# A change to a kernel

A Trainium2 kernel in raw Bass. Each change is traced through the code before it is run; then its result is given, and at the end why.

## The inputs

From the reference program:

~~~python
D_MODEL = 1024
BATCH = 1
SEQ = 512
DEPTH = 1
D_MIX = D_MODEL
ATTN_HEAD_DIM = 64
ATTN_HEADS = (D_MIX // 2) // ATTN_HEAD_DIM
ATTN_KV_HEADS = 2
ATTN_WIDTH = ATTN_HEADS * ATTN_HEAD_DIM
ATTN_KV_WIDTH = ATTN_KV_HEADS * ATTN_HEAD_DIM
WINDOW = 128
BLOCK = 128
ROPE_THETA = 10000.0
GLA_HEADS = 4
GLA_WIDTH = D_MIX - ATTN_WIDTH
GLA_DV = GLA_WIDTH // GLA_HEADS
GLA_DK = GLA_DV // 2
GLA_QK_WIDTH = GLA_HEADS * GLA_DK
GLA_GATE_RANK = 16
GLA_GATE_TAU = 16.0
GLA_CHUNK = 64
D_FF = 2816
PLE_DIM = 256
EPS = 1e-6
IN_SIZES = (ATTN_WIDTH, ATTN_KV_WIDTH, ATTN_KV_WIDTH,
            GLA_QK_WIDTH, GLA_QK_WIDTH, GLA_WIDTH, GLA_GATE_RANK, GLA_WIDTH)
D_IN = sum(IN_SIZES)
DEPTH_2 = 2
MEM_LEN = 256
BLOCK_Q = 128
CONV_W = 3
CONV_CH = D_MODEL // 2
DIFF_HEADS = 4
DIFF_HEAD_DIM = 64
DIFF_V_DIM = 2 * DIFF_HEAD_DIM
DIFF_QK = DIFF_HEADS * 2 * DIFF_HEAD_DIM
DIFF_WIDTH = DIFF_HEADS * DIFF_V_DIM
EVEN_IN = 3 * CONV_CH + 2 * DIFF_QK + DIFF_WIDTH
SB_HEADS = 16
def setup_inputs(seed=0):
    out = dict(first_inputs(seed))
    for name, value in second_inputs(seed + 1).items():
        if name != "x":
            out[name + "_2"] = value
    return out
def setup_inputs(seed=0):
    import zlib
    import numpy as np
    out = dict(_drawn_inputs(seed))
    spreads = {}
    factors = {'q_norm': 8.0,
     'k_norm': 7.386,
     'attn_sinks': 8.0,
     'ple_gate_norm': 4.704,
     'norm_xattn_2': 8.0,
     'norm_mem_2': 8.0,
     'norm_ffn_2': 3.997,
     'even_q_gain_2': 7.149,
     'even_k_gain_2': 7.4,
     'even_subln_2': 6.174,
     'x_q_gain_2': 8.0,
     'x_k_gain_2': 8.0}
    for name, (base, spread) in spreads.items():
        noise = np.random.default_rng([zlib.crc32(name.encode()), seed]).standard_normal(out[name].shape)
        drawn = base * np.exp(spread * noise) if base else spread * noise
        out[name] = __import__('jax').numpy.asarray(drawn.astype(out[name].dtype))
    for name, factor in factors.items():
        out[name] = (out[name] * factor).astype(out[name].dtype)
    return out
~~~

## The kernel

This version passes the check below. Parts that the changes do not touch are left out, as marked.

~~~python
from contextlib import ExitStack
import concourse.bass as bass
import numpy as np
from concourse import mybir
P = 128
SEQ = 512
D = 1024
KT = D // P
DFF = 2816
FT = DFF // P
EPS = 1e-6
NEG = -1e30
TILES = 16
SLAB = TILES * P
# ... lines 15 to 23 left out
MLP_SLABS = sum(GROUPS) + DOWN * len(GROUPS)
MIX1_SLABS = 10
# ... lines 26 to 28 left out
ODD_SLABS = 12
CROSS_SLABS = 12
AT_MLP1 = 0
AT_MIX1 = AT_MLP1 + MLP_SLABS
# ... lines 33 to 38 left out
AT_ODD = AT_CONV0 + MLP_SLABS
# ... lines 40 to 43 left out
TRI = 10 * P
# ... lines 45 to 55 left out
SQUARES_MIX1 = 4 + 1 + 4
# ... lines 57 to 68 left out
    at, ends, i = {}, {}, 0
# ... lines 70 to 83 left out
    at, out = 0, {}
# ... lines 85 to 97 left out
    def done(self, sem):
        k = sem.name
        self.n[k] = self.n.get(k, 0) + 1
        self.eng.wait_ge(sem, self.i * self.per.get(k, 0) + self.n[k])
# ... lines 102 to 109 left out
def build(nc, wstream, gains, conv_w, lam_in, base, rope, later, gla_masks, alibi, gate_up,
          x_in, p_in, mem_in, out):
    ctx = ExitStack()
    with ctx:
        def sb(name, shape, dt=FP32, scope=ctx):
            return scope.enter_context(nc.sbuf_tensor(name, shape, dt))
        def sem(name):
            return ctx.enter_context(nc.semaphore(name))
        with ExitStack() as s:
            od_s = sb("od_s", [P, 2, TRI], FP32, s)
        with ExitStack() as s:
            od_lo = sb("od_lo", [P, 2, TRI], FP32R, s)
            od_hi = sb("od_hi", [P, 2, TRI], FP32R, s)
        op_hi = sb("op_hi", [P, KT, SEQ], FP32R)
        op_lo = sb("op_lo", [P, KT, SEQ], FP32R)
        w_hi = sb("w_hi", [P, 4, SLAB], FP32R)
        w_lo = sb("w_lo", [P, 4, SLAB], FP32R)
        with ExitStack() as s:
# ... lines 128 to 133 stand in the diff
                rank_parts = sb("rank_parts", [3 * RANK, SEQ], FP32R, t)
                m1_glr = sb("m1_glr", [P, NB, 3, RANK], FP32, t)
            m1_gk = sb("m1_gk", [P, 2, SEQ], FP32, s)
            m1_gv = sb("m1_gv", [P, NB, SEQ], FP32, s)
            with ExitStack() as t:
                mix_hi = sb("mix_hi", [P, 2, SEQ], FP32R, t)
                mix_lo = sb("mix_lo", [P, 2, SEQ], FP32R, t)
            m1_gog = sb("m1_gog", [P, 4, SEQ], FP32, s)
            m1_b = sb("m1_b", [P, 2, SEQ], FP32, s)
            m1_la = sb("m1_la", [P, 2, SEQ], FP32, s)
        with ExitStack() as s:
            pl_g = sb("pl_g", [P, 2, SEQ], FP32, s)
        with ExitStack() as s:
# ... lines 147 to 150 left out
        with ExitStack() as s:
            cr_q = sb("cr_q", [P, KT, SEQ], FP32, s)
            with ExitStack() as t:
                cr_m = sb("cr_m", [P, KT, MEM], FP32, t)
            with ExitStack() as t:
# ... lines 156 to 160 left out
        with ExitStack() as s:
# ... lines 162 to 165 left out
        w_raw = sb("w_raw", [P, 2, SLAB])
# ... lines 167 to 169 left out
        with ExitStack() as s:
            od_s_even = sb("od_s_even", [P, 2, FAR], FP32, s)
        with ExitStack() as s:
            od_lo_even = sb("od_lo_even", [P, 2, FAR], FP32R, s)
        sq = sb("sq", [P, 2, SEQ])
# ... lines 175 to 180 stand in the diff
        rs_col = sb("rs_col", [P, 8])
        with ExitStack() as s:
            od_hi_even = sb("od_hi_even", [P, 2, FAR], FP32R, s)
        sums = sb("sums", [P, SEQ])
        with ExitStack() as s:
            sums_hi = sb("sums_hi", [P, SEQ], FP32R, s)
        tmp = sb("tmp", [P, SEQ])
        ident_r = sb("ident_r", [P, P], FP32R)
        sums_r = sb("sums_r", [P, 2, P], FP32R)
        ones_r, halves_r = sums_r[:, 0, :], sums_r[:, 1, :]
        ones, halves = ones_r.bitcast(FP32), halves_r.bitcast(FP32)
        neg_sinks = sb("neg_sinks", [P, 8])
        def gcol(name, k=0, n=1):
            return g_sb[:, GAIN[name] + k:GAIN[name] + k + n]
        with ExitStack() as s:
            sil = sb("sil", [P, 2, SEQ], FP32, s)
            with ExitStack() as t:
# ... lines 198 to 204 left out
        with ExitStack() as s:
            m1_q = sb("m1_q", [P, 4, SEQ], FP32, s)
            gl_end = sb("gl_end", [P, 2, NB], FP32, s)
            with ExitStack() as t:
# ... lines 209 to 215 left out
            with ExitStack() as t:
# ... lines 217 to 222 left out
        with ExitStack() as s:
            ev_c = sb("ev_c", [P, SEQ], FP32, s)
            with ExitStack() as t:
# ... lines 226 to 232 left out
        with ExitStack() as s:
# ... lines 234 to 236 left out
        with ExitStack() as s:
# ... lines 238 to 240 left out
            od_a = sb("od_a", [P, 2, TRI], FP32, s)
        ps = ctx.enter_context(nc.psum_tensor("ps", [P, 8, SEQ], FP32))
        w_landed = [sem(f"w_landed{i}") for i in range(2)]
# ... lines 244 to 249 stand in the diff
        w_ready = sem("w_ready")
        slab_done = sem("slab_done")
# ... lines 252 to 258 left out
        op_ready = sem("op_ready")
# ... lines 260 to 265 left out
        xsq_used = sem("xsq_used")
# ... lines 267 to 275 left out
        rs_used = sem("rs_used")
        v_step = sem("v_step")
# ... lines 278 to 334 left out
        aux = {k: sem("landed_" + k) for k in
               ["m1_c", "gup", "gl_mask", "p", "bias", "lam", "mem0", "mem1", "taps0", "taps1", "od_mask"]}
        out_written = sem("out_written")
# ... lines 338 to 344 stand in the diff
            if AT_MIX1 + MIX1_SLABS <= c < AT_MIX1 + MIX1_SLABS + DOWN:
                return [5, 0, 2, 5][c - AT_MIX1 - MIX1_SLABS]
            if AT_EVEN + EVEN_FIRST <= c < AT_EVEN + EVEN_SLABS:
# ... lines 348 to 358 left out
        def piece_of_slab(tile, q):
            n = KT // PIECES * P
            return tile.rearrange("p (j q n) -> p j q n", j=2, q=PIECES, n=n)[:, :, q, :]
# ... lines 362 to 368 left out
        def sums_parts():
            return sums_hi[:], sums_lo[:]
        def even_parts(i):
# ... lines 372 to 377 stand in the diff
            return query_hi[:, h % 2, :], query_lo[:, h % 2, :]
        def gl_raw(bp):
            return ps[:, 4 + 2 * bp:6 + 2 * bp, :].rearrange("p c (a n) -> p (c a) n", n=P)
# ... lines 381 to 392 left out
        def query_bank(job):
            return 6 + job % 2
        def unit_bank(u):
            return [4, 6, pair_of(AT_ODD + ODD_SLABS - 2)][u]
        def unit_z(u):
            return ps[:, unit_bank(u):unit_bank(u) + 2, 0:UNIT_COLUMNS[u]]
        def stick_bank(t):
# ... lines 400 to 405 stand in the diff
                tiles = (od_s, od_hi, od_lo)
            return [tile[:, :, at:at + w] for tile in tiles]
        def head_sums():
            return ps[:, 4:6, 256:512]
        def spread(ap, n):
            return ap.unsqueeze(1).to_broadcast([ap.shape[0], n, ap.shape[1]])
# ... lines 412 to 417 stand in the diff
                sp.dma_start(piece_of_slab(w_raw[:, 0, :], q), piece_of_slab(wstream[0], q)
                             ).then_inc(piece_landed[0][q], 16)
                sp.dma_start(x[:, 2 * q:2 * q + 2, :].rearrange("p k n -> p (k n)"),
                             x_in[:, 2 * q * SEQ:(2 * q + 2) * SEQ]).then_inc(x_landed[q], 16)
            for q in range(PIECES):
                sp.dma_start(piece_of_slab(w_raw[:, 1, :], q), piece_of_slab(wstream[1], q)
                             ).then_inc(piece_landed[1][q], 16)
            sp.dma_start(base_in[:, 0:3 * P], base).then_inc(base_landed, 16)
            pairs = (SLABS - 2) // 2
            with sp.Fori(0, pairs) as i:
                for c in range(2):
                    sp.wait_ge(w_ready, 2 * i + (c + 1))
                    sp.dma_start(w_raw[:, c, :],
                                 wstream[bass.ds(2 * i + (c + 2), 1)].rearrange("a p n -> (a p) n")
                                 ).then_inc(w_landed[c], 16)
            for s in range(2 + 2 * pairs, SLABS):
                sp.wait_ge(w_ready, s - 1)
                sp.dma_start(w_raw[:, s % 2, :], wstream[s]).then_inc(w_landed[s % 2], 16)
            for d in range(DOWN - 1):
                sp.wait_ge(acc_free, SLABS - DOWN + d + 3)
                sp.dma_start(out[:, 2 * d * SEQ:(2 * d + 2) * SEQ],
                             x[:, 2 * d:2 * d + 2, :].rearrange("p k n -> p (k n)")).then_inc(out_written, 16)
            for j in range(2):
                k = KT - 2 + j
                if j:
                    sp.wait_ge(acc_free, SLABS + 2)
                else:
                    sp.wait_ge(half_kept, 1)
                sp.dma_start(out[:, k * SEQ:(k + 1) * SEQ], x[:, k, :]).then_inc(out_written, 16)
            sp.wait_ge(out_written, 16 * (DOWN + 1))
        @block.gpsimd
        def _(pool):
            for t in range(5):
                pool.wait_ge(rs_used, t + 1)
# ... lines 452 to 457 left out
        def _(pe):
# ... lines 459 to 464 left out
            def to_features(c, off=0, hi=op_hi, lo=op_lo, kt=KT, cols=SEQ, wait=None, last=False,
# ... lines 466 to 485 left out
                mm.then_inc(slab_done, 1)
            def to_positions(c, cols=256, beside={}):
# ... lines 488 to 490 left out
                for r in range(NB):
# ... lines 492 to 497 left out
                    if r == NB - 1:
                        mm.then_inc(slab_done, 1)
                    if r in beside:
                        beside[r]()
            def sum_squares(tiles, mat=ones, cols=SEQ, bank=None):
                if n["job"] >= 2:
                    pe.wait_ge(rs_ready, n["job"] - 1)
                bank = JOB_BANKS[n["job"] % 2] if bank is None else bank
                for k in range(tiles):
                    pe.wait_ge(sq_ready, n["sq"] + 1)
                    mm_(ps[:, bank, 0:cols], mat, sq[:, n["sq"] % 2, 0:cols],
                        start=(k == 0), stop=(k == tiles - 1)).then_inc(sq_summed, 1)
                    n["sq"] += 1
                n["job"] += 1
            def sum_cut(mat, parts, bank, count=1, cols=SEQ):
                n["cut"] += 1
                pe.wait_ge(sq_cut, n["cut"])
                if n["job"] >= 2:
                    pe.wait_ge(rs_ready, n["job"] - 1)
                for i, part in enumerate(parts):
                    mm = mm_(ps[:, bank, 0:cols], mat, part, start=(i == 0), stop=(i == 1))
                mm.then_inc(sq_summed, count)
                n["sq"] += count
                n["job"] += 1
            def sum_rows(cols=SEQ, in_parts=True):
# ... lines 523 to 525 left out
                if n["job"]:
                    pe.wait_ge(rs_ready, n["job"])
# ... lines 528 to 541 left out
            def sum_pair():
                pe.wait_ge(rs_ready, n["job"] - 1)
# ... lines 544 to 549 left out
            def by_halves(c, kt, half, hi=h_hi, lo=h_lo, last=False):
                start_slab(c)
                for j in range(2):
# ... lines 553 to 559 left out
                    mm.then_inc(slab_done if j else half, 1)
            def embeddings(c):
                start_slab(c)
                pe.wait_ge(p_cut, 2)
                for o in range(KT):
# ... lines 565 to 571 left out
                    mm.then_inc(emb_done if o < KT - 1 else slab_done, 1)
            def mlp(at, emb=False):
# ... lines 574 to 586 left out
                up(at, wait=(op_ready, n["op"]), pieces=(at == 0))
# ... lines 588 to 605 left out
            def project(at, memory=False, first=0):
                for d in range(first, DOWN):
                    to_features(at + d, wait=(op_ready, n["op"]) if d == 0 else None, last=(d == DOWN - 1))
# ... lines 609 to 611 left out
            def quarter_features(c, q, halves_first=False):
                if q == 0:
                    start_slab(c)
                j, upper = (q % 2, q // 2) if halves_first else (q // 2, q % 2)
# ... lines 616 to 622 left out
                if q == 3:
                    mm.then_inc(slab_done, 1)
            def eighth_features(c, e):
# ... lines 626 to 633 left out
                if e == 7:
                    mm.then_inc(slab_done, 1)
            def eighth_positions(c, e):
# ... lines 637 to 647 left out
                if e == 7:
                    mm.then_inc(slab_done, 1)
            def attention(slabs, items, score_parts, p_blocks, outputs, turn_banks, between, scored=None, late=()):
                i0, N, T = n["it"], len(items), len(turn_banks)
                pe.wait_ge(rs_used, n["job"])
                for i in range(N + 3):
                    if i < N:
# ... lines 655 to 659 left out
                        for o, l, r, _ in parts:
                            mm_(o, l, r, start=True, stop=False, skip_group_check=True)
                        for o, _, _, bias in parts:
# ... lines 663 to 675 left out
                    if i >= 3:
                        pe.wait_ge(pt_copied, i0 + i - 2)
                        outputs(i0 + i - 3, *items[i - 3])
# ... lines 679 to 687 stand in the diff
            to_features(c + 1, between=sum_rows, between_at=0)
            for t in range(2):
                sum_cut(halves_r, mix_parts(t), JOB_BANKS[n["job"] % 2])
            to_features(c + 2, js=(0,))
            for t in range(2):
                sum_cut(halves_r, mix_parts(t), JOB_BANKS[n["job"] % 2])
            to_positions(c + 3, P + RANK)
            sum_cut(halves_r, mix_parts(0), JOB_BANKS[n["job"] % 2])
# ... lines 696 to 710 left out
            def slide_scores(i, t, b):
                lo = max(b - 1, 0) * P
                w = (b + 1) * P - lo
                return [(ps[:, 4 + 2 * (i % 2) + j, 0:w], m1_q[64 * j:64 * j + 64, t, b * P:(b + 1) * P],
                         m1_k[64 * j:64 * j + 64, lo:(b + 1) * P], m1_band[:, 2 * P - w:2 * P]) for j in range(2)]
            def slide_between(i):
                if i // 8 == 1:
                    eighth_positions(AT_MIX1 + MIX1_FIRST + 1, i % 8)
                else:
                    eighth_features(AT_MIX1 + MIX1_FIRST + i // 8, i % 8)
# ... lines 721 to 760 left out
            def gl_fill(e):
                if e == 24:
                    pe.wait_ge(slide_copied, 4)
                eighth_features(AT_MIX1 + MIX1_FIRST + e // 8, e % 8)
# ... lines 765 to 784 left out
            pe.wait_ge(acc_free, AT_MIX1 + MIX1_SLABS + 2)
# ... lines 786 to 792 left out
            for bp in range(2):
                pe.wait_ge(gl_c_ready, 2 * (LEVELS - MASKED) + bp + 1)
                for j in range(2):
                    for b in range(2):
                        for t in range(2):
                            h, blk = 2 * t + j, 2 * bp + b
                            mm = mm_(ps[:, h, blk * P:(blk + 1) * P], m1_gv[:, blk, h * P:(h + 1) * P],
# ... lines 800 to 812 stand in the diff
                        mm_(o, w_hi[:, c % 4, w], op_hi[:, k, :], start=(k == 0), stop=False)
                        mm_(o, w_hi[:, c % 4, w], op_lo[:, k, :], start=False, stop=False)
                        mm = mm_(o, w_lo[:, c % 4, w], op_hi[:, k, :], start=False, stop=(k == KT - 1))
                if upper:
# ... lines 817 to 827 stand in the diff
                to_features(c + d, last=(d == DOWN - 1))
            n["op"] += KT
            mlp(AT_MLP2, True)
            to_features(AT_PLE, wait=(op_ready, n["op"]))
# ... lines 832 to 836 left out
            for d in range(4):
                to_features(c + d, wait=(op_ready, n["op"]) if d == 0 else None,
                            between=sum_rows if d == 1 else None)
                if d:
                    for t in range(2):
                        sum_cut(halves_r, even_parts(t), JOB_BANKS[n["job"] % 2])
            to_positions(c + 4)
            for t in range(2):
                sum_cut(halves_r, even_parts(t), JOB_BANKS[n["job"] % 2])
# ... lines 846 to 864 left out
            def out_tile(c, k, first=False, last=False):
                pe.wait_ge(op_ready, n["op"] + DIFF_OPERANDS.index(k) + 1)
# ... lines 867 to 871 left out
                if last:
                    mm.then_inc(slab_done, 1)
            def head_sum(h):
                pe.wait_ge(sq_ready, n["sq"] + 1)
                for j in range(2):
                    mm = mm_(head_sums()[:, j, :], ones, sq[:, n["sq"] % 2, j * 256:(j + 1) * 256],
                             start=True, stop=True, skip_group_check=True)
                mm.then_inc(sq_summed, 1)
                n["sq"] += 1
                n["job"] += 1
            def diff_scored(i):
                if i in (8, 12):
                    head_sum(i // 4 - 2)
                elif i in (10, 14):
                    pe.wait_ge(rs_ready, n["job"])
# ... lines 887 to 919 left out
            def cross(at, layer):
# ... lines 921 to 923 left out
                def project_keys(h):
                    c = at + KEY_SLABS[h]
                    if h >= 2:
                        pe.wait_ge(rs_ready, n["job"] - (h == 3))
# ... lines 928 to 941 left out
                    mm.then_inc(slab_done, 1)
                def project_values(h, rows=(0, 1)):
                    c = at + VALUE_SLABS[h]
                    if rows[0] == 0:
                        if h == 2:
                            pe.wait_ge(rs_ready, n["job"] - 1)
# ... lines 948 to 959 left out
                    if rows[-1] == 1:
                        mm.then_inc(slab_done, 1)
                def out_part(j, tiles):
                    c = at + CROSS_SLABS
                    for k in tiles:
                        pe.wait_ge(op_ready, n["op"] + k + 1)
# ... lines 966 to 969 left out
                    if j and tiles[-1] == KT - 1:
                        mm.then_inc(slab_done, 1)
# ... lines 972 to 974 left out
                for h in range(4):
                    if h == 0:
                        to_features(at + QUERY_SLABS[h], wait=(op_ready, n["op"]), between=sum_rows)
# ... lines 978 to 983 left out
                for i in range(N + 2):
                    if i < N:
                        h, half = CROSS_ITEMS[i]
                        if half == 0:
                            pe.wait_ge(rs_used, job0 + (5 + h if h else 2))
# ... lines 989 to 1020 left out
                    if i >= 2:
# ... lines 1022 to 1026 left out
                        elif half == 0 and h >= 1:
                            pe.wait_ge(op_ready, n["op"] + 2 * h)
# ... lines 1029 to 1039 left out
                pe.wait_ge(op_ready, n["op"] + 6)
# ... lines 1041 to 1048 left out
            for d in range(8):
                to_features(AT_ODD + d, wait=(op_ready, n["op"]) if d == 0 else None,
# ... lines 1051 to 1067 left out
            def stick_exponent(t, u):
                pe.wait_ge(softplus_cut, 3 * t + u + 1)
                for j in range(2):
                    _, hi, lo = unit_parts(t, u)
# ... lines 1072 to 1074 left out
                    for kb in UNITS[u]:
                        z = block_at(kb)[1]
                        for b in range(kb + 1, NB):
                            (of, at), w = block_at(b), SEQ - b * P
                            a0 = z + (b - kb) * P
                            _, hi, lo = unit_parts(t, of)
# ... lines 1081 to 1101 left out
            pe.wait_ge(acc_free, AT_ODD + ODD_SLABS + 1)
            for t in range(PAIRS):
# ... lines 1104 to 1106 left out
                if t == 1:
                    pe.wait_ge(acc_free, AT_ODD + ODD_SLABS + 2)
# ... lines 1109 to 1120 left out
        def _(act):
# ... lines 1122 to 1125 left out
            def high(c, off=0, half=0):
# ... lines 1127 to 1129 left out
                if c >= 4:
                    act.wait_ge(slab_done, off + (c - 3))
                elif c == 3:
                    act.wait_ge(slab_done, off + 1)
                f_(w_hi[:, c % 4, :], w_raw[:, c % 2, :], ACT.Copy).then_inc(w_hi_ready, 1)
# ... lines 1135 to 1150 left out
            def inverse_rms(size, cols=SEQ, tiles=1, bank=None, src=None):
                n["summed"] += tiles
                act.wait_ge(sq_summed, n["summed"])
                if n["job"] >= 2:
                    act.wait_ge(rs_used, n["job"] - 1)
# ... lines 1156 to 1161 left out
                f_(o, src, ACT.Ln, bias=gcol("eps"), scale=1.0 / size).then_inc(a_step, 1)
# ... lines 1163 to 1170 left out
            def norm_x(name, at, early):
                def high_part(k):
                    f_(op_hi[:, k, :], x[:, k, :], ACT.Copy, scale=gcol(name, k)).then_inc(op_hi_ready, 1)
# ... lines 1174 to 1202 left out
            def inverse_rms_x(row=rs_x, columns=None):
# ... lines 1204 to 1208 left out
                for dst, src in pairs:
                    f_(dst, src, ACT.Ln, bias=gcol("eps"), scale=1.0 / D).then_inc(a_step, 1)
# ... lines 1211 to 1214 left out
            def mlp(at, conv=False, emb=False):
# ... lines 1216 to 1251 left out
                if emb:
                    high(AT_EMB + 3)
                    for o in range(KT):
                        if o < KT - 1:
                            act.wait_ge(emb_done, o + 1)
                        else:
                            act.wait_ge(slab_done, AT_EMB + 1)
# ... lines 1259 to 1278 left out
            def exponentials(it, s, width, sinks=None, ring=3):
                act.wait_ge(m_ready, it + 1)
                st = 10 * (it % 3)
                for j in range(2):
# ... lines 1283 to 1285 left out
                    if sinks is not None:
                        ins = f_(stat[:, st + 6 + j:st + 7 + j], gcol("sinks", sinks + j), ACT.Exp,
# ... lines 1288 to 1316 left out
                        copies(i0 + i - 2, i - 2)
                n["it"] += N
            def high_piece(c, q):
# ... lines 1320 to 1327 stand in the diff
                high_piece(0, q)
                if q == 0:
                    act.wait_ge(gains_landed, 16)
                for k in range(2 * q, 2 * q + 2):
                    act.wait_ge(x_landed[q] if k else x_first, 16)
                    f_(op_hi[:, k, :], x[:, k, :], ACT.Copy, scale=gcol("ffn1", k)).then_inc(op_hi_ready, 1)
# ... lines 1334 to 1343 left out
            norm_x("mix", AT_MIX1, True)
            load("m1_c", m1_c[:], rope)
            load("gup", m1_gup[:], gate_up)
            c = AT_MIX1
# ... lines 1348 to 1370 left out
            sp = sq[:].rearrange("p a n -> p (a n)")
            f_(sp, m1_la[:].rearrange("p a n -> p (a n)"), ACT.Abs).then_inc(a_step, 1)
            done(a_step)
            f_(sp, sp, ACT.Exp, scale=-1.0).then_inc(a_step, 1)
            done(a_step)
            f_(sp, sp, ACT.Ln, bias=1.0).then_inc(soft_ready, 1)
# ... lines 1377 to 1423 left out
            act.wait_ge(acc_free, AT_MIX1 + MIX1_SLABS + 2)
            f_(m1_gog[:], m1_gog[:], ACT.Silu).then_inc(silu_ready, 1)
# ... lines 1426 to 1452 left out
            def mixer_high(k):
                f_(op_hi[:, k, :], x[:, k, :], ACT.Copy, scale=gcol("mix0", k)).then_inc(op_hi_ready, 1)
# ... lines 1455 to 1563 left out
            norm_x("mix1", AT_ODD, True)
            load("od_mask", od_mask[:].rearrange("p a b -> p (a b)"), later)
            for d in range(12):
                high(AT_ODD + d + 3)
# ... lines 1568 to 1572 left out
            def soft(t, u):
                buf, _, _ = unit_parts(t, u)
                act.wait_ge(z_done, 3 * t + u + 1)
                f_(buf, unit_z(u), ACT.Exp).then_inc(a_step, 1)
                done(a_step)
                f_(buf, buf, ACT.Ln, bias=1.0).then_inc(sp_ready, 1)
            def weights(t, u):
# ... lines 1580 to 1588 stand in the diff
                if t < PAIRS - 1:
                    soft(t + 1, 0)
                weights(t, 2)
            load_memory(1)
            high(AT_ODD + ODD_SLABS + 3)
            act.wait_ge(stick_ready, PAIRS)
            memory_high(1)
            for d in range(1, DOWN - 1):
                high(AT_ODD + ODD_SLABS + d + 3)
# ... lines 1598 to 1603 left out
        def _(dve):
            mine = Signals(dve)
            done = mine.done
            n = {"op": 0, "job": 0, "it": 0, "rot": 0, "h": 0, "taps": 0, "tile": 0, "xsq": 0,
                 "x_op": 0, "norm": 0, "sums": 0}
            v = nc.vector
            def cut(src, hi, lo, signal):
                v.tensor_copy(hi, src).then_inc(v_step, 1)
                done(v_step)
                v.tensor_tensor(lo, src, hi.bitcast(FP32), ALU.subtract).then_inc(signal, 1)
                done(signal)
            def operand(k, src):
                cut(src, op_hi[:, k, :], op_lo[:, k, :], op_ready)
                n["op"] += 1
            def apply(dst, src, gain, cols=SEQ, last=True):
                dve.wait_ge(rs_ready, n["job"] + 1)
                ins = v.scalar_tensor_tensor(dst, src, gain, rs[:, n["job"] % 2, 0:cols], ALU.mult, ALU.mult)
                if last:
                    ins.then_inc(rs_used, 1)
                    done(rs_used)
                    n["job"] += 1
                else:
                    ins.then_inc(v_step, 1)
                    done(v_step)
            def low_part(name, k):
# ... lines 1629 to 1631 left out
                v.scalar_tensor_tensor(op_lo[:, k, :], x[:, k, :], gcol(name, k), op_hi[:, k, :].bitcast(FP32),
                                       ALU.mult, ALU.subtract).then_inc(op_ready, 1)
                done(op_ready)
            def add_squares(k, cols=SEQ, made=sq):
# ... lines 1636 to 1638 left out
                if k == 0:
                    if n["sums"]:
                        dve.wait_ge(sums_summed, n["sums"])
                    n["sums"] += 1
                    v.tensor_copy(sums[:, 0:cols], src).then_inc(xsq_used, 1)
                else:
                    v.tensor_tensor(sums[:, 0:cols], sums[:, 0:cols], src, ALU.add).then_inc(xsq_used, 1)
                done(xsq_used)
            def cut_sums():
                hi, lo = sums_parts()
                v.tensor_copy(hi, sums[:]).then_inc(v_step, 1)
                done(v_step)
                v.tensor_tensor(lo, sums[:], hi.bitcast(FP32), ALU.subtract).then_inc(sums_cut, 1)
                done(sums_cut)
            def cut_squares(src, parts):
                hi, lo = parts
                v.tensor_copy(hi, src).then_inc(v_step, 1)
                done(v_step)
                v.tensor_tensor(lo, src, hi.bitcast(FP32), ALU.subtract).then_inc(sq_cut, 1)
                done(sq_cut)
            def cut_square_of(at_sq, parts):
                dve.wait_ge(sq_ready, at_sq + 1)
                cut_squares(sq[:, at_sq % 2, :], parts)
# ... lines 1662 to 1695 left out
            def onto_x(c, d, off=0, half=1.0):
                dve.wait_ge(slab_done, off + (c + 1))
# ... lines 1698 to 1706 left out
            def keep(c, dsts, scale=None):
                dve.wait_ge(slab_done, c + 1)
# ... lines 1709 to 1720 left out
            def keep_rows(c, dst, cols=256):
                dve.wait_ge(slab_done, c + 1)
# ... lines 1723 to 1730 left out
            def update_and_norm(c, name, scale=1.0, early=False, first=0, beside=None, ahead=None):
# ... lines 1732 to 1739 left out
                if name is None:
                    for j in range(2):
                        k = KT - 2 + j
                        if j:
                            dve.wait_ge(slab_done, SLABS)
# ... lines 1745 to 1750 left out
            def mlp(at, name, conv=False, scale=0.5, emb=False):
                def up(c, f, i):
                    dve.wait_ge(slab_done, 12 * i + (c + 1))
                    if conv:
                        v.tensor_tensor(u_buf[:, 0, :], acc(c, 0), rs_x[:], ALU.mult).then_inc(scaled_ready, 1)
                        done(scaled_ready)
                        v.tensor_tensor(u_buf[:, 1, :], acc(c, 1), rs_x[:], ALU.mult).then_inc(acc_free, 1)
                        done(acc_free)
                        for j in range(2):
                            dve.wait_ge(tap_ready, 16 * i + (n["taps"] + 2 * f + j + 1))
                            buf, u = conv_buf[:, j, :], u_buf[:, j, :]
# ... lines 1762 to 1770 left out
                    else:
                        v.tensor_tensor(sil[:, c % 2, :], acc(c, 0), rs_x[:], ALU.mult).then_inc(scaled_ready, 1)
                        done(scaled_ready)
                        v.tensor_tensor(tmp[:], acc(c, 1), rs_x[:], ALU.mult).then_inc(acc_free, 1)
# ... lines 1775 to 1777 left out
                    v.tensor_tensor(tmp[:], sil[:, c % 2, :], value, ALU.mult).then_inc(v_step, 1)
                    done(v_step)
                    slot = f % 8
                    v.tensor_copy(h_hi[:, slot, :], tmp[:]).then_inc(v_step, 1)
# ... lines 1782 to 1865 left out
            def attention(N, maxs, probs, outs, c, between, ends, beside={}, outs_first=False, first=0):
                i0 = n["it"]
                for i in range(N + 4):
# ... lines 1869 to 1877 left out
                        low(c + ends[i - 1] + 3)
                    if i in ends:
                        between(ends[i])
# ... lines 1881 to 1886 stand in the diff
            done(acc_free)
            def low_piece(c, q):
                if q < PIECES - 1:
                    dve.wait_ge(piece_hi_ready, (PIECES - 1) * c + q + 1)
                else:
                    dve.wait_ge(w_hi_ready, c + 1)
                v.tensor_tensor(piece_of_slab(w_lo[:, c, :], q), piece_of_slab(w_raw[:, c, :], q),
                                piece_of_slab(w_hi[:, c, :].bitcast(FP32), q), ALU.subtract
# ... lines 1895 to 1906 left out
            c = AT_MIX1
# ... lines 1908 to 1910 left out
            def rotated(t):
                tile = rotated_tile(t)
                dve.wait_ge(rot_ready[t], 64)
                v.tensor_tensor(tmp[:], swapped(t), sin, ALU.mult).then_inc(rot_read, 1)
# ... lines 1915 to 1917 left out
                v.tensor_tensor(tile, tile, tmp[:], ALU.add).then_inc(v_step, 1)
# ... lines 1919 to 1937 left out
            dve.wait_ge(slab_done, c + 4)
# ... lines 1939 to 1966 left out
            dve.wait_ge(slab_done, c + 5)
# ... lines 1968 to 1973 left out
            v.tensor_scalar(neg_sinks[:], gcol("sinks", 0, 8), -1.0, None, ALU.mult).then_inc(v_step, 1)
# ... lines 1975 to 2079 left out
            for l in range(2, LEVELS + 1):
# ... lines 2081 to 2086 left out
                if l == 5:
                    keep(c + 8, [m1_gog[:, 0, :], m1_gog[:, 1, :]])
            keep(c + 9, [m1_gog[:, 2, :], m1_gog[:, 3, :]])
            for t in range(4):
# ... lines 2091 to 2101 stand in the diff
            for k in range(2):
                cut(pl_p[:, k, :], pl_hi[:, k, :], pl_lo[:, k, :], p_cut)
            def scale_embedding(tiles):
                for k in tiles:
                    v.scalar_tensor_tensor(pl_e[:, k, :], pl_e[:, k, :], gcol("ple", k), rs_emb, ALU.mult,
# ... lines 2107 to 2117 left out
            def gate(k):
# ... lines 2119 to 2121 left out
                else:
                    dve.wait_ge(slab_done, c + 1)
                signal = acc_free if k % 2 else gate_scaled
                v.tensor_tensor(pl_g[:, k % 2, :], acc(c, k % 2), rs_x[:], ALU.mult).then_inc(signal, 1)
                done(signal)
            def onto_x_gated(k):
                dve.wait_ge(gated, k + 1)
                v.tensor_tensor(tmp[:], pl_g[:, k % 2, :], pl_e[:, k, :], ALU.mult).then_inc(v_step, 1)
                done(v_step)
                v.tensor_tensor(x[:, k, :], x[:, k, :], tmp[:], ALU.add).then_inc(gated_x, 1)
# ... lines 2132 to 2158 left out
            def convolve(d):
                c = AT_EVEN + EVEN_FIRST
                dve.wait_ge(slab_done, c + d + 1)
                v.tensor_tensor(tmp[:], acc(c + d, 0), rs_x[:], ALU.mult).then_inc(v_step, 1)
                done(v_step)
                v.tensor_tensor(ev_c[:], acc(c + d, 1), rs_x[:], ALU.mult).then_inc(acc_free, 1)
                done(acc_free)
                v.tensor_tensor(ev_c[:], tmp[:], ev_c[:], ALU.mult).then_inc(v_step, 1)
# ... lines 2167 to 2175 left out
            def scale_gated(d):
                for t in range(2 * d, 2 * d + 2):
                    v.tensor_tensor(ev_y[:, t, :], ev_y[:, t, :], rs_x[:], ALU.mult).then_inc(v_step, 1)
                    done(v_step)
            def out_gate(d):
                c = AT_EVEN + EVEN_FIRST
                dve.wait_ge(slab_done, c + 4 + d + 1)
# ... lines 2183 to 2222 left out
            v.tensor_scalar(stat[:, 35:36], gcol("subln"), 1.0 - LAM0, None, ALU.mult).then_inc(v_step, 1)
# ... lines 2224 to 2242 left out
            def head_operands():
                dve.wait_ge(slab_done, AT_EVEN + EVEN_SLABS)
# ... lines 2245 to 2264 left out
            def cross(of, at, layer):
                def keep_keys(h):
                    c = at + KEY_SLABS[h]
                    dve.wait_ge(slab_done, c + 1)
# ... lines 2269 to 2271 left out
                def keep_values(h):
                    c = at + VALUE_SLABS[h]
                    dve.wait_ge(slab_done, c + 1)
# ... lines 2275 to 2360 left out
            low(AT_ODD + 2)
            use_rs_x()
            for d in range(4):
                keep(AT_ODD + d, [od_q[:, 2 * d, :], od_q[:, 2 * d + 1, :]], scale=0.125)
                low(AT_ODD + d + 3)
                if d == 1:
                    rs_to_columns()
# ... lines 2368 to 2382 stand in the diff
                done(o_read)
            for d in range(4):
# ... lines 2385 to 2395 stand in the diff
                if t < PAIRS - 1:
                    softplus(t + 1, 0)
            dve.wait_ge(arg_ready, 3 * PAIRS)
            for t in range(KT - 1):
                operand(t, od_q[:, t, :])
            dve.wait_ge(stick_ready, PAIRS)
            operand(KT - 1, ps[:, stick_bank(PAIRS - 1), :])
            memory_low(1)
            cross(AT_ODD + ODD_SLABS, AT_CROSS1, 1)
# ... lines 2405 to 2547 left out
~~~

## The check

Each version is built for the chip and then run in the instruction-level simulator with its race detector on. The run must end, and the outputs must be finite and agree with the reference within bounds. A version can fail by a data race, a semaphore race, a deadlock, NaN or inf, wrong values, a read of memory that it has not written, or a refusal by the build. The simulator fills memory that was never written with NaN and refuses most reads of bytes that still belong to an earlier tile.

## Change 1, to the kernel above

~~~diff
--- before.py
+++ after.py
@@ -128,6 +128,9 @@
             h_hi = sb("h_hi", [P, 8, SEQ], FP32R, s)
             h_lo = sb("h_lo", [P, 8, SEQ], FP32R, s)
         with ExitStack() as s:
+            with ExitStack() as t:
+                out_hi = sb("out_hi", [P, 2, SEQ], FP32R, t)
+                out_lo = sb("out_lo", [P, 2, SEQ], FP32R, t)
             m1_gq = sb("m1_gq", [P, 2, SEQ], FP32, s)
             with ExitStack() as t:
                 gup_parts = sb("gup_parts", [3 * RANK, 2, P], FP32R, t)
@@ -175,6 +178,10 @@
         with ExitStack() as s:
             base_in = sb("base_in", [P, SEQ], FP32, s)
             sums_lo = sb("sums_lo", [P, SEQ], FP32R, s)
+        with ExitStack() as s:
+            od_s_first = sb("od_s_first", [P, 2, 3 * P], FP32, s)
+        with ExitStack() as s:
+            od_lo_first = sb("od_lo_first", [P, 2, 3 * P], FP32R, s)
         rs = sb("rs", [P, 2, SEQ])
         rs_x = sb("rs_x", [P, SEQ])
         rs_mem = sb("rs_mem", [P, MEM])
@@ -244,6 +251,7 @@
         piece_landed = [[sem(f"piece_landed{c}{q}") for q in range(PIECES)] for c in range(2)]
         piece_hi_ready = sem("piece_hi_ready")
         piece_ready = sem("piece_ready")
+        zeros_ready = sem("zeros_ready")
         half_done = sem("half_done")
         half_kept = sem("half_kept")
         w_hi_ready = sem("w_hi_ready")
@@ -338,7 +346,7 @@
         SS = 4
         JOB_BANKS = [4, 7]
         SUM_AT = 4
-        WARMING = 10
+        AHEAD = 7
         def pair_of(c):
             if AT_MIX1 + MIX1_FIRST <= c < AT_MIX1 + MIX1_FIRST + 2:
                 return 0
@@ -372,6 +380,8 @@
             return even_hi[:, i % 2, :], even_lo[:, i % 2, :]
         def mix_parts(i):
             return mix_hi[:, i % 2, :], mix_lo[:, i % 2, :]
+        def out_parts(h):
+            return out_hi[:, h % 2, :], out_lo[:, h % 2, :]
         def key_parts():
             return query_hi[:, 1, 0:MEM], query_lo[:, 1, 0:MEM]
         def query_parts(h):
@@ -400,6 +410,8 @@
             return pair_of(AT_ODD + ODD_SLABS - 1) + t % 2
         def unit_parts(t, u):
             at, w = UNIT_AT[u], UNIT_COLUMNS[u]
+            if t == 0 and u == 1:
+                return od_s_first[:], od_hi[:, :, at:at + w], od_lo_first[:]
             if u == 0 and t % 2 == 0:
                 tiles = (od_s_even, od_hi_even, od_lo_even)
             else:
@@ -412,6 +424,8 @@
         block = ctx.enter_context(nc.Block())
         @block.sync
         def _(sp):
+            sp.dma_start(piece_of_slab(w_raw[:, 0, :], 0), piece_of_slab(wstream[0], 0)
+                         ).then_inc(piece_landed[0][0], 16)
             for k, landed in enumerate((x_first, x_landed[0])):
                 sp.dma_start(x[:, k, :], x_in[:, k * SEQ:(k + 1) * SEQ]).then_inc(landed, 16)
             for q in range(1, PIECES):
@@ -679,9 +693,9 @@
                     if i in late:
                         between(i)
                 n["it"] += N
-            pe.wait_ge(piece_hi_ready, 1)
-            for _ in range(WARMING):
-                mm_(ps[:, 7, 0:2 * P], w_hi[:, 0, 0:P], w_hi[:, 0, 0:2 * P], start=True, stop=True)
+            pe.wait_ge(zeros_ready, 1)
+            for _ in range(AHEAD):
+                mm_(ps[:, 7, 0:2 * P], tmp[:, 0:P], tmp[:, 0:2 * P], start=True, stop=True)
             mlp(AT_MLP1)
             c = AT_MIX1
             to_features(c, wait=(op_ready, n["op"]))
@@ -800,13 +814,13 @@
                                      gl_a[:, bp, 4 * j + 2 * b + t, :], start=False, stop=(blk == NB - 1),
                                      skip_group_check=True)
             mm.then_inc(gl_o_ready, 1)
-            def half_features(c, upper):
+            def head_sum(h):
+                sum_cut(ones_r, out_parts(h), JOB_BANKS[n["job"] % 2])
+            def half_features(c, upper, sums={}):
                 for k in range(KT // 2 * upper, KT // 2 * (upper + 1)):
-                    if not upper and c == AT_MIX1 + MIX1_SLABS:
-                        if k:
-                            sum_squares(1)
-                        pe.wait_ge(op_ready, n["op"] + k + 1)
-                    if upper:
+                    if k in sums:
+                        head_sum(sums[k])
+                    if upper or c == AT_MIX1 + MIX1_SLABS:
                         pe.wait_ge(op_ready, n["op"] + k + 1)
                     for j in range(2):
                         o, w = acc(c, j), slice((j * KT + k) * P, (j * KT + k + 1) * P)
@@ -817,11 +831,11 @@
                     mm.then_inc(slab_done, 1)
             c = AT_MIX1 + MIX1_SLABS
             start_slab(c)
-            half_features(c, 0)
-            sum_squares(1)
+            half_features(c, 0, {2: 0, 3: 1})
+            head_sum(2)
             start_slab(c + 1)
-            pe.wait_ge(op_ready, n["op"] + 6)
-            half_features(c + 1, 0)
+            pe.wait_ge(rs_used, n["job"] - 1)
+            half_features(c + 1, 0, {1: 3})
             half_features(c, 1)
             half_features(c + 1, 1)
             for d in range(2, DOWN):
@@ -1320,8 +1334,6 @@
                 act.wait_ge(piece_landed[c][q], 16)
                 f_(piece_of_slab(w_hi[:, c, :], q), piece_of_slab(w_raw[:, c, :], q), ACT.Copy
                    ).then_inc(piece_hi_ready if q < PIECES - 1 else w_hi_ready, 1)
-            act.dma_start(piece_of_slab(w_raw[:, 0, :], 0), piece_of_slab(wstream[0], 0)
-                          ).then_inc(piece_landed[0][0], 16)
             act.dma_start(g_sb[:], gains).then_inc(gains_landed, 16)
             logs_and_exps()
             for q in range(PIECES):
@@ -1580,9 +1592,11 @@
                 act.wait_ge(arg_ready, 3 * t + u + 1)
                 f_(od_a[:, :, UNIT_AT[u]:UNIT_AT[u] + UNIT_COLUMNS[u]], unit_z(u), ACT.Exp).then_inc(a_made, 1)
             soft(0, 0)
+            soft(0, 1)
             act.wait_ge(slab_done, AT_ODD + ODD_SLABS)
             for t in range(PAIRS):
-                soft(t, 1)
+                if t:
+                    soft(t, 1)
                 soft(t, 2)
                 weights(t, 0)
                 weights(t, 1)
@@ -1881,6 +1895,8 @@
                     if i in beside:
                         beside[i]()
                 n["it"] += N
+            v.memset(tmp[:, 0:2 * P], 0.0).then_inc(zeros_ready, 1)
+            done(zeros_ready)
             v.memset(stat[:, 36:37], 0.0).then_inc(acc_free, 1)
             done(acc_free)
             v.memset(stat[:, 37:38], 0.0).then_inc(acc_free, 1)
@@ -2091,11 +2107,26 @@
                 operand(t, m1_q[:, t, :])
             dve.wait_ge(silu_ready, 1)
             dve.wait_ge(gl_o_ready, 1)
-            for h in range(4):
-                apply(tmp[:], ps[:, h, :], gcol("gla_out"))
-                v.tensor_tensor(tmp[:], tmp[:], m1_gog[:, h, :], ALU.mult).then_inc(v_step, 1)
+            def cut_out(h):
+                cut_square_of(SQUARES_MIX1 - 4 + h, out_parts(h))
+            def normed(h):
+                apply(m1_b[:, h % 2, :], ps[:, h, :], gcol("gla_out"))
+            def gated_out(h):
+                out = m1_b[:, h % 2, :]
+                v.tensor_tensor(out, out, m1_gog[:, h, :], ALU.mult).then_inc(v_step, 1)
                 done(v_step)
-                operand(4 + h, tmp[:])
+                operand(4 + h, out)
+            cut_out(0)
+            cut_out(1)
+            normed(0)
+            cut_out(2)
+            normed(1)
+            cut_out(3)
+            gated_out(0)
+            gated_out(1)
+            for h in range(2, 4):
+                normed(h)
+                gated_out(h)
             low(c + 12)
             update_and_norm(AT_MIX1 + MIX1_SLABS, "ffn2")
             dve.wait_ge(aux["p"], 16)
@@ -2368,15 +2399,20 @@
             for d in range(4):
                 keep(AT_ODD + 4 + d, [od_k[:, 2 * d, :], od_k[:, 2 * d + 1, :]])
                 low(AT_ODD + d + 7)
-            def softplus(t, u):
-                buf, hi, lo = unit_parts(t, u)
+            def softplus_of(t, u):
+                buf, _, _ = unit_parts(t, u)
                 dve.wait_ge(sp_ready, 3 * t + u + 1)
                 v.scalar_tensor_tensor(buf, buf, SOFTPLUS_LINEAR, unit_z(u), ALU.min, ALU.max).then_inc(v_step, 1)
                 done(v_step)
+            def softplus_parts(t, u):
+                buf, hi, lo = unit_parts(t, u)
                 v.tensor_copy(hi, buf).then_inc(v_step, 1)
                 done(v_step)
                 v.tensor_tensor(lo, buf, hi.bitcast(FP32), ALU.subtract).then_inc(softplus_cut, 1)
                 done(softplus_cut)
+            def softplus(t, u):
+                softplus_of(t, u)
+                softplus_parts(t, u)
             def stick_out(t):
                 dve.wait_ge(stick_ready, t + 1)
                 v.tensor_copy(od_q[:, t, :], ps[:, stick_bank(t), :]).then_inc(o_read, 1)
@@ -2385,11 +2421,15 @@
                 if d == 3:
                     low(AT_ODD + 14)
                     softplus(0, 0)
+                    softplus_of(0, 1)
+                    dve.wait_ge(slab_done, AT_ODD + ODD_SLABS)
+                    softplus_parts(0, 1)
                 keep_rows(AT_ODD + 8 + d, od_v[:, :, d * 256:(d + 1) * 256])
                 if d < 3:
                     low(AT_ODD + d + 11)
             for t in range(PAIRS):
-                softplus(t, 1)
+                if t:
+                    softplus(t, 1)
                 softplus(t, 2)
                 if t:
                     stick_out(t - 1)
~~~

### Trace

1. Hunks in order.
- New `out_hi`/`out_lo` (4096 B per partition each) in a closed scope beneath `m1_gq`.
- New `od_s_first`/`od_lo_first` (3072 B each) in closed scopes beneath `rs`.
- New `zeros_ready`; `AHEAD` replaces `WARMING`.
- `out_parts`; `unit_parts` gets a case for t=0, u=1.
- The DMA of slab 0, piece 0 moves from ACT to SP.
- The opening matmuls read `tmp`.
- PE head sums use `sum_cut(ones_r, ...)`; an op_ready wait becomes `rs_used, n["job"] - 1`.
- ACT issues `soft(0, 1)` before its slab_done wait.
- DVE adds the memset, `cut_out`/`normed`/`gated_out` through `m1_b`, and splits softplus.

2. Opening. DVE: `v.memset(tmp[:, 0:2 * P], 0.0).then_inc(zeros_ready, 1)`. PE: `pe.wait_ge(zeros_ready, 1)`, then seven fp32 matmuls into bank 7. Both operands are fp32 in SBUF, 128 columns stationary and 256 moving, 1 KiB of one bank. Does a later write to `tmp` race with PE's reads? The first printed one, in `up`, follows a slab_done wait. The Trainium skill's TensorE page says matmuls complete in program order, so slab_done covers these seven.

3. The removed `piece_hi_ready` wait: the first projection is `up(at, ..., pieces=(at == 0))`, whose wait lines are left out. `low_piece` waits for the high piece before it makes the low piece, so a consumer that waits for low pieces is covered. The moved DMA raises the same `piece_landed[0][0]` by 16 before ACT's wait for 16, and SP needs nothing first. This closes.

4. Space and aliasing. A closed scope hands its bytes on: `out_hi` lies on `m1_gq` (0 to 4096). After it the gup/rank scope closes, so `m1_gk` sits at 4096 to 8192, exactly `out_lo`. Are gq or gk still read? The first cut follows `dve.wait_ge(gl_o_ready, 1)`. That is PE's last GLA matmul, reading `m1_gv` and `gl_a`, and PE's score reads are earlier in its order. `m1_b` is likewise an input to the earlier levels. The individual ACT readers are in left-out lines, but their results feed this matmul. `h_hi` and `pl_g` come later over these bytes. The peak does not grow.

5. Square indices. Before the heads PE makes 2 + 2 + 1 = 5 cut sums. `SQUARES_MIX1 - 4 + h` = 5, 6, 7, 8, so waits are sq_ready 6 to 9 and slots 1, 0, 1, 0. The constant 9 agrees.

6. Reuse of slots. `cut_out(2)` writes `out_parts` slot 0. Has PE read head 0's parts? `cut_out(2)` follows `normed(0)`, whose rs_ready comes from ACT's `sq_summed` wait on head 0's `sum_cut`. `cut_out(3)` follows `normed(1)` the same way. ACT's refill of `sq` is paced by sq_summed, which now comes after sq_cut, after DVE's read of `sq`; the square-making lines themselves are left out.

7. Circular waits over the heads, J jobs before. PE: tiles 0 and 1 need operands 1 and 2, made before the heads. head_sum(0) needs cut 0 and rs_ready J-1; head_sum(1) needs cut 1 and rs_ready J; head_sum(2) needs cut 2 and rs_ready J+1; then `rs_used` for J+3-1 = J+2; head_sum(3) needs rs_ready J+2. DVE reaches rs_used J+2 after cut 0, cut 1, normed(0), cut 2, normed(1). Normed(1) needs only head 1's sum and inverse. ACT's third inverse needs rs_used J+1, which normed(0) gives. No edge leads back to PE's later instructions, whether ACT interleaves squares before or after an inverse.

8. Banks. c has `[5,0,2,5][0]` = 5, banks 5 and 6; c+1 banks 0 and 1. The c+1 matmuls overwrite heads 0 and 1 in banks 0 and 1. rs_used J+2 says both `apply` reads finished; ACT's square reads precede through sq_ready and cuts. c+2 takes banks 2 and 3 only after `half_features(c, 1)` has waited for op_ready n+8. Sums go to banks 4 and 7, ordered by rs_ready. This closes, although the old wait for operand 6 is gone.

9. DVE values: `normed(2)` overwrites `m1_b` slot 0 after `gated_out(0)` has cut it, with `done` between. `apply` has one PSUM tensor input. The sum of high and low parts against `ones_r` gives the sum with 1.0 weights. PE's `head_sum` is redefined later in the same function, but the calls run before that.

10. Stick part. `od_s_first` and `od_lo_first` share one start. Does the low part destroy its source? hi is taken first, then `lo = buf - hi` writes each element over itself, as with `od_s`/`od_lo`. Width 3*P = 384 must equal unit 1's width; the blocks are 512, 384, 256 and 128 wide, unit 1's constant is left out, and 384, the middle block alone, is likely.

11. These bytes lie on `rs` (4096 B) and over `sums_lo`; `rs_x`, at 4096 onward, is untouched. Does anything need `rs` while they live? The odd projections scale with `rs_x` or `rs_col`; the row sums that read `sums_lo` precede the scores on PE, and ACT writes after z_done 2. The next `rs` jobs belong to cross, after the pairs.

12. `od_hi` lies over op_hi/op_lo, live until the last odd slab. `softplus_of(0, 1)` writes only `od_s_first`; `dve.wait_ge(slab_done, AT_ODD + ODD_SLABS)` stands before `softplus_parts(0, 1)`. ACT's early write also avoids them.

13. Deadlock question: DVE now waits for sp_ready 2 before keeping slab 11. ACT needs z_done 2. PE's printed wait before the pair loop is acc_free AT_ODD+13, which two initial increments and the keep of slab 10 give. The +2 form, needing slab 11, stands under `t == 1`. Unit 1 of pair 0 must be issued before that, so DVE is not waiting on itself. The line issuing it is left out.

14. Order of sp_ready and softplus_cut stays 0,0; 0,1; 0,2, and the `if t` guards prevent a second pass.

15. No fault found. The riskiest new access is `od_s_first` written over `rs` before the projections end, closed by z_done. Second is the overwrite of banks 0 and 1, closed by rs_used J+2. The forecast is a pass.

Verdict before the run: it passes the check (chance of passing: 84 in 100).

### Result

The version failed with a data race.

~~~text
RaceCondition: Single-core race (core 0)
WRITE(sums_hi) without proper synchronization with prior op READ(tmp) which is PE instruction #7, but this WRITE is only synchronized with PE instructions through #0.
Prior Instruction I-144 :  PE Matmult out=[dt.float32@ps_set+3584:[[4096, 128], [1, 256]]] in=[dt.float32@tmp_set:[[512, 128], [1, 256]], dt.float32@tmp_set:[[512, 128], [1, 128]]] start_tensor_calc=True stop_tensor_calc=True tile_size=(128, 128) tile_position=(0, 0) 
Current Instruction I-13844 : DVE TensorCopy wait:S[xsq_used]>=8 out=[dt.float32r@sums_hi_set:[[512, 128], [1, 512]]] in=[dt.float32@sums_set:[[512, 128], [1, 512]]]  update:S[v_step]++1
~~~

## Trying a fix

The message pairs PE instruction #7, an opening matmul that reads `tmp`, with a later DVE write of `sums_hi`, which knows of PE only through #0. `sums_hi` stands in a scope closed just before `tmp` is allocated, and both have 2048 bytes per partition, so they share their bytes. Step 2 looked only for writes named `tmp`. The first `cut_sums`, after xsq_used reaches 8, comes before the first `up` and its slab_done wait. `zeros_ready` orders PE after the memset, but nothing orders DVE after PE's reads. Reading `tmp` in the `AHEAD` matmuls set this off. A repair can signal the last read and make `cut_sums` wait. A second count of `zeros_ready` does so from printed lines; another tile would rest on unseen accesses. `up` then follows the same wait.

~~~diff
--- before.py
+++ after.py
@@ -696,5 +696,6 @@
             pe.wait_ge(zeros_ready, 1)
             for _ in range(AHEAD):
-                mm_(ps[:, 7, 0:2 * P], tmp[:, 0:P], tmp[:, 0:2 * P], start=True, stop=True)
+                mm = mm_(ps[:, 7, 0:2 * P], tmp[:, 0:P], tmp[:, 0:2 * P], start=True, stop=True)
+            mm.then_inc(zeros_ready, 1)
             mlp(AT_MLP1)
             c = AT_MIX1
@@ -1661,4 +1662,5 @@
             def cut_sums():
                 hi, lo = sums_parts()
+                dve.wait_ge(zeros_ready, 2)
                 v.tensor_copy(hi, sums[:]).then_inc(v_step, 1)
                 done(v_step)
~~~

PE finishes its matmuls in order, so the second count covers all seven reads before `sums_hi` is written. The increment follows PE's wait and the memset's count, so the earlier waits for 1 do not race with it. PE needs nothing from DVE beyond the memset, hence no cycle; later calls find the count already reached. Space is unchanged. The main risk is a hidden fault in the head or stick parts, whose reuse rests partly on left-out lines. A pass is likely. Chance of passing: 79 in 100.

The patched version passed the check.

The run confirms the added order; the patched version was not run on a chip. The patch removes the reported race, changes no output, and keeps the opening matmuls on `tmp`. It gives up the overlap of the first `cut_sums` with them. "PE needs nothing from DVE beyond the memset" holds for those seven matmuls alone: `pe.wait_ge(op_ready, n["op"] + k + 1)` waits on DVE again. The call of `cut_sums` is left out, so its place before `up` is inferred.

## Why change 1 failed

The rule that decides, from the message: a write needs an ordering with every earlier read of its bytes, under whichever name they were read. Before the change the opening matmuls read `w_hi`, whose columns read there ACT next rewrites for slab 4, after `act.wait_ge(slab_done, off + (c - 3))`. `tmp` had no such reader at the start.

On a chip the harm would be nil: the read bytes feed only a product in bank 7 that is thrown away, since the printed sum groups open with `start=(k == 0)` or `start=(i == 0)`, which overwrites. The failure is the checker's objection. Not run on a chip.

The trace in hindsight. Step 2 went wrong. It asked "Does a later write to `tmp` race with PE's reads?" and closed with "The first printed one, in `up`, follows a slab_done wait". It searched for the name `tmp`, not for its bytes, and assumed that no other tile writes them. The declaration of `sums_hi`, `return sums_hi[:], sums_lo[:]` and `v.tensor_copy(hi, sums[:])` in `cut_sums` were printed and together show a second writer.

The one printed wait on PE in `add_squares`, `dve.wait_ge(sums_summed, n["sums"])`, stands under `if n["sums"]` and is skipped for the first sum. Some lines of `low_part` and `add_squares` are left out, but the message shows that no wait covers the reads. The slab_done wait in `up` comes too late, since `up` scales by `rs_x`, a value that depends on those very sums.

The aliasing test was done for `out_hi` in step 4 and `od_s_first` in step 11, yet not for the old tile that gained a new reader. Step 15 therefore ranked the wrong accesses. The recounts in steps 5, 7, 8 and 13 hold, and the patched version keeps those changes.

To carry over. When an existing tile gains a new reader, list every tile that shares its bytes, those of closed scopes included. Find the first later write under each name, and check that it is ordered after that read, by a direct wait or through other waits.
